# A change to a kernel

A Trainium2 kernel in Tile for eight cores. Each change is traced through the code before it is run; then its result is given, and at the end why.

## The inputs

From the reference program:

~~~python
D_MODEL = 1024
BATCH = 1
SEQ = 512
DEPTH = 1
N_MEM = 256
RMS_EPS = 1e-6
GN_EPS = 1e-5
ATT_HEADS = 8
ATT_HEAD_DIM = 64
ATT_WIDTH = ATT_HEADS * ATT_HEAD_DIM
ROT_DIM = ATT_HEAD_DIM // 4
ROPE_THETA = 500000.0
DILATED_PATTERNS = ((128, 1), (512, 4), (2048, 16))
RET_HEADS = 4
RET_HEAD_DIM = 128
RET_WIDTH = RET_HEADS * RET_HEAD_DIM
RET_CHUNK = 128
RET_ROPE_THETA = 10000.0
MIX_WIDTH = ATT_WIDTH + RET_WIDTH
IN_PROJ_WIDTH = 3 * ATT_WIDTH + 4 * RET_WIDTH
XATT_HEADS = 4
XATT_HEAD_DIM = D_MODEL // XATT_HEADS
FFN_HIDDEN = -(-(8 * D_MODEL) // (3 * 256)) * 256
kernel_name = "hymba_dilated_retention_hybrid_layer"
_drawn_inputs = setup_float32
def setup_float32(seed: int = 0) -> dict:
    key = jax.random.key(0)
    ks = jax.random.split(key, 20)
    def w(k, shape, fan_in):
        return jax.random.normal(k, shape, jnp.float32) * (fan_in ** -0.5)
    def gain(k, n):
        return 1.0 + 0.05 * jax.random.normal(k, (DEPTH, n), jnp.float32)
    return {
        "x": jax.random.normal(ks[0], (BATCH, SEQ, D_MODEL), jnp.float32),
        "mem": jax.random.normal(ks[1], (BATCH, N_MEM, D_MODEL), jnp.float32),
        "pre_mix_g": gain(ks[2], D_MODEL),
        "post_mix_g": gain(ks[3], D_MODEL),
        "w_in": w(ks[4], (DEPTH, D_MODEL, IN_PROJ_WIDTH), D_MODEL),
        "attn_gn_g": gain(ks[5], ATT_WIDTH),
        "ret_gn_g": gain(ks[6], RET_WIDTH),
        "w_out": w(ks[7], (DEPTH, MIX_WIDTH, D_MODEL), MIX_WIDTH),
        "pre_mem_g": gain(ks[8], D_MODEL),
        "post_mem_g": gain(ks[9], D_MODEL),
        "mem_norm_g": gain(ks[10], D_MODEL),
        "w_q_mem": w(ks[11], (DEPTH, D_MODEL, D_MODEL), D_MODEL),
        "w_kv_mem": w(ks[12], (DEPTH, D_MODEL, 2 * D_MODEL), D_MODEL),
        "w_o_mem": w(ks[13], (DEPTH, D_MODEL, D_MODEL), D_MODEL),
        "pre_ffn_g": gain(ks[14], D_MODEL),
        "post_ffn_g": gain(ks[15], D_MODEL),
        "w_gate_up": w(ks[16], (DEPTH, D_MODEL, 2 * FFN_HIDDEN), D_MODEL),
        "w_down": w(ks[17], (DEPTH, FFN_HIDDEN, D_MODEL), FFN_HIDDEN),
    }
def setup_float32(seed=0):
    import zlib
    import numpy as np
    out = dict(_drawn_inputs(seed))
    spreads = {}
    factors = {'ret_gn_g': 2.731}
    for name, (base, spread) in spreads.items():
        noise = np.random.default_rng([zlib.crc32(name.encode()), seed]).standard_normal(out[name].shape)
        drawn = base * np.exp(spread * noise) if base else spread * noise
        out[name] = __import__('jax').numpy.asarray(drawn.astype(out[name].dtype))
    for name, factor in factors.items():
        out[name] = (out[name] * factor).astype(out[name].dtype)
    return out
def setup_inputs():
    return {k: jnp.asarray(v).astype(jnp.bfloat16) for k, v in setup_float32(0).items()}
~~~

## The kernel

This version passes the check below.

~~~python
import math
import ml_dtypes
import numpy as np
import concourse.bass as bass
from concourse import mybir
from concourse.libnrt import PhysicalAddress
from concourse.replica_groups import get_dma_mask_from_physical, logical_to_physical_core_id
F32 = mybir.dt.float32
BF = mybir.dt.bfloat16
AF = mybir.ActivationFunctionType
OP = mybir.AluOpType
AX = mybir.AxisListType
GROUPS = [list(range(8))]
def input_shard_spec():
    return {"w_down": (None, ("core_a", "core_b", "hbm"), None)}
def _tables():
    p = np.arange(128)
    pos = (np.arange(4)[None, :] * 128 + p[:, None]).astype(np.float64)
    ident = np.eye(128)
    causal = (p[None, :] >= p[:, None]).astype(np.float64)
    inv = 10000.0 ** (-(np.arange(0, 128, 2) / 128.0))
    ang = pos[:, :, None] * inv
    cosr = np.cos(ang).reshape(128, 256)
    sinr = np.sin(ang).reshape(128, 256)
    inva = 500000.0 ** (-(np.arange(0, 16, 2) / 16.0))
    anga = pos[:, :, None] * inva
    ca, sa = np.cos(anga), np.sin(anga)
    acos = np.repeat(np.concatenate([ca, ca], -1)[:, :, None, :], 2, axis=2).reshape(128, 128)
    asin = np.repeat(np.concatenate([-sa, sa], -1)[:, :, None, :], 2, axis=2).reshape(128, 128)
    bfa = np.concatenate([acos, asin], 1).astype(ml_dtypes.bfloat16)
    bfb = np.concatenate([causal, cosr, sinr], 1).astype(ml_dtypes.bfloat16)
    delta = 384 + p[:, None] - np.arange(512)[None, :]
    c = ((delta >= 0) & (delta <= 128)).astype(int) + ((delta >= 0) & (delta % 4 == 0)) + ((delta >= 0) & (delta % 16 == 0))
    amask = np.where(c > 0, 8.0 * np.log(np.maximum(c, 1)), -1e30).astype(np.float32)
    gam = np.zeros((4, 128, 8), np.float32)
    for h in range(4):
        lg = math.log(1.0 - 2.0 ** (-5.0 - h))
        gam[h, :, 0:4] = 4e-5 * np.exp(-2.0 * lg * pos)
        gam[h, :, 4:8] = np.exp(-lg * pos) * 128 ** -0.5
    return ident.astype(ml_dtypes.bfloat16), bfa, bfb, amask, gam
def kernel(tc, ins, outs):
    nc = tc.nc
    out = outs[0]
    V, S, G, T = nc.vector, nc.scalar, nc.gpsimd, nc.tensor
    ident_np, bfa_np, bfb_np, amask_np, gam_np = _tables()
    ident_d = nc.inline_tensor(ident_np, name="c_ident")
    bfa_d = nc.inline_tensor(bfa_np, name="c_bfa")
    bfb_d = nc.inline_tensor(bfb_np, name="c_bfb")
    amask_d = nc.inline_tensor(amask_np, name="c_amask")
    gam_d = nc.inline_tensor(gam_np, name="c_gam")
    dma = nc.sync.dma_start
    pid = nc.sync.partition_id()
    c64 = nc.sync.snap(pid * 64)
    oth64 = nc.sync.snap(((pid // 2) * 2 + 1 - pid % 2) * 64)
    hd = nc.sync.snap(pid // 2)
    c128 = nc.sync.snap(hd * 128)
    h256 = nc.sync.snap(hd * 256)
    c352 = nc.sync.snap(pid * 352)
    ET = mybir.EngineType
    with tc.sbuf_pool(name="sb", bufs=1) as sb, tc.sbuf_pool(name="wk", bufs=2) as wk, tc.psum_pool(name="ps", bufs=1) as ps:
        def B(i, shape, dt=F32):
            return ps.tile(shape, dt, tag=f"b{i}", name=f"b{i}")
        yA = sb.tile([128, 8, 64], BF, name="yA")
        GK = ((0, 4), (1, 5), (2, 6, 3, 7))
        GA = [sb.tile([128, len(ks), 8, 128], BF, name=f"GA{i}") for i, ks in enumerate(GK)]
        VOA = sb.tile([128, 8, 1024], BF, name="VOA")
        hA = [sb.tile([128, 2, 8, 64], BF, name=f"hA{i}") for i in range(4)]
        RA = sb.tile([128, 8, 64], F32, name="RA")
        pA = [sb.tile([128, 8, w], BF, name=f"pA{i}") for i, w in enumerate((256, 128, 128))]
        oA = [sb.tile([128, 8, 256], BF, name=f"oA{i}") for i in range(2)]
        every = [yA, GA[0], VOA, *hA, RA, *pA[0:2], *oA, pA[2], GA[1], GA[2]]
        for t in oA:
            G.memset(t[:], 0.0)
        with tc.collective(replica_groups=GROUPS, shared_outs=[e[:] for e in every], sems=len(every)) as cc, tc.manual_schedule(engines={ET.PE, ET.Pool, ET.Activation, ET.DVE}):
            def send(i, src, **kw):
                inc = cc.remote_dma_broadcast_einops(every[i][:], src, remote_sem=cc.sems[i], **kw)
                cc.wait_inc(cc.sems[i], inc, acquire=[every[i][:]])
            grow = sb.tile([128, 128], BF, name="grow")
            grow2 = sb.tile([128, 128], BF, name="grow2")
            V.memset(grow[:], 0.0)
            V.memset(grow2[:], 0.0)
            nhalf = sb.tile([128, 8], F32, name="nhalf")
            V.memset(nhalf[:], -0.5)
            ones1 = sb.tile([1, 64], BF, name="ones1")
            V.memset(ones1[:], 1.0)
            warm = sb.tile([128, 512], BF, name="warm")
            V.memset(warm[:], 0.0)
            ident = sb.tile([128, 128], BF, name="ident")
            S.dma_start(out=ident[:], in_=ident_d[:, :])
            S.dma_start(out=grow[0:8, :], in_=ins["pre_mix_g"][0, :].rearrange("(k p) -> k p", p=128))
            x_sb = sb.tile([128, 4, 1024], BF, tag="a8", name="x_sb")
            dma(out=x_sb[:, 0, :], in_=ins["x"][0, 0:128, :])
            for t in range(1, 4):
                dma(out=x_sb[:, t, :], in_=ins["x"][0, t * 128:(t + 1) * 128, :])
            win = ins["w_in"][0].rearrange("(k p) (j c) -> p k j c", p=128, c=512)
            watt = sb.tile([128, 8, 192], BF, tag="d3", name="watt")
            for j in range(3):
                dma(out=watt[:, :, j * 64:(j + 1) * 64], in_=win[:, :, j, bass.ds(c64, 64)])
            bfa = sb.tile([128, 256], BF, name="bfa")
            dma(out=bfa[:], in_=bfa_d[:, :])
            acos = bfa[:, 0:128].rearrange("p (t j f) -> p t j f", t=4, j=2)
            asin = bfa[:, 128:256].rearrange("p (t j f) -> p t j f", t=4, j=2)
            wret = sb.tile([128, 8, 448], BF, tag="c7", name="wret")
            def load_wret(kc):
                ks = slice(kc * 4, kc * 4 + 4)
                dma(out=wret[:, ks, 0:128], in_=win[:, ks, 3, bass.ds(c128, 128)])
                dma(out=wret[:, ks, 128:256], in_=win[:, ks, 4, bass.ds(c128, 128)])
                dma(out=wret[:, ks, 256:320], in_=win[:, ks, 5, bass.ds(c64, 64)])
                dma(out=wret[:, ks, 320:384], in_=win[:, ks, 5, bass.ds(oth64, 64)])
                dma(out=wret[:, ks, 384:448], in_=win[:, ks, 6, bass.ds(c64, 64)])
            load_wret(0)
            amask = sb.tile([128, 512], F32, name="amask")
            dma(out=amask[:], in_=amask_d[:, :])
            load_wret(1)
            mem = sb.tile([128, 1024], BF, tag="e2", name="mem")
            dma(out=mem[:], in_=ins["mem"][0, bass.ds((pid % 2) * 128, 128), :])
            gmem = sb.tile([128, 1024], BF, name="gmem")
            dma(out=gmem[:], in_=ins["mem_norm_g"][0:1, :].to_broadcast([128, 1024]))
            bfb = sb.tile([128, 640], BF, name="bfb")
            dma(out=bfb[:], in_=bfb_d[:, :])
            causal = bfb[:, 0:128]
            cosr = bfb[:, 128:384].rearrange("p (t f) -> p t f", t=4)
            sinr = bfb[:, 384:640].rearrange("p (t f) -> p t f", t=4)
            wkv = sb.tile([128, 8, 512], BF, tag="a8", name="wkv")
            wkv_v = ins["w_kv_mem"][0].rearrange("(k p) (j c) -> p k j c", p=128, c=1024)
            def load_wkv(j):
                for kc in range(2):
                    ks = slice(kc * 4, kc * 4 + 4)
                    dma(out=wkv[:, ks, j * 256:(j + 1) * 256], in_=wkv_v[:, ks, j, bass.ds(h256, 256)])
            load_wkv(0)
            wq = sb.tile([128, 8, 256], BF, name="wq")
            wq_v = ins["w_q_mem"][0].rearrange("(k p) c -> p k c", p=128)
            for kc in range(2):
                ks = slice(kc * 4, kc * 4 + 4)
                dma(out=wq[:, ks, :], in_=wq_v[:, ks, bass.ds(h256, 256)])
            gam = sb.tile([128, 8], F32, name="gam")
            dma(out=gam[:], in_=gam_d[bass.ds(hd, 1), :, :].rearrange("o p f -> (o p) f"))
            for i, n in enumerate(["mem_norm_g", "pre_mem_g", "pre_ffn_g"]):
                dma(out=grow2[i * 8:(i + 1) * 8, :], in_=ins[n][0, :].rearrange("(k p) -> k p", p=128))
            dma(out=grow2[24:25, 0:64], in_=ins["attn_gn_g"][:, bass.ds(c64, 64)])
            dma(out=grow2[24:25, 64:128], in_=ins["ret_gn_g"][:, bass.ds(c64, 64)])
            load_wkv(1)
            wo = sb.tile([128, 2, 1024], BF, name="wo")
            wo_v = ins["w_o_mem"][0, bass.ds(h256, 256), :].rearrange("(k p) c -> p k c", p=128)
            for k in range(2):
                dma(out=wo[:, k, :], in_=wo_v[:, k, :])
            xown = sb.tile([128, 512], BF, name="xown")
            for n in range(2):
                dma(out=xown[n * 64:(n + 1) * 64, :], in_=ins["x"][0, bass.ds(c64, 64), n * 512:(n + 1) * 512])
            prow = sb.tile([1, 3, 1024], BF, name="prow")
            for i, nme in enumerate(["post_mix_g", "post_mem_g", "post_ffn_g"]):
                dma(out=prow[:, i, :], in_=ins[nme][0:1, :])
            wout = sb.tile([128, 8, 1024], BF, name="wout")
            for rc_ in range(4):
                for b in range(2):
                    dma(out=wout[b * 64:(b + 1) * 64, rc_ * 2:rc_ * 2 + 2, :], in_=ins["w_out"][0, b * 512 + rc_ * 128:b * 512 + rc_ * 128 + 128, :].rearrange("(r p) c -> p r c", p=64))
            def rsq(ssum, n, eps, name, w=1):
                v = sb.tile([128, w], F32, name=name + "v")
                r = sb.tile([128, w], F32, name=name)
                V.tensor_scalar(v[:], ssum, 1.0 / n, eps, OP.mult, OP.add)
                G.tensor_tensor(r[:], v[:], nhalf[:, 0:w], OP.pow)
                return r, v
            dummy = sb.tile([1, 8], F32, name="dummy")
            V.memset(dummy[:], 1.0)
            epsc = sb.tile([128, 1], F32, name="epsc")
            V.memset(epsc[:], 1e-6)
            def act_set(func):
                S.activation(dummy[:], dummy[:], func)
            def std(ssum, eps, name):
                d = sb.tile([128, 1], F32, name=name)
                S.activation(d[:], ssum, AF.Sqrt, scale=1.0 / 1024, bias=eps)
                return d
            def fill(n, bank):
                wps = B(bank, [128, 512])
                for _ in range(n):
                    T.matmul(wps[:], warm[:, 0:128], warm[:], start=True, stop=True)
            def gk(i, w):
                return gcol[:, i * 8:(i + 1) * 8].unsqueeze(2).to_broadcast([128, 8, w])
            fill(6, 5)
            gcol = sb.tile([128, 40], F32, name="gcol")
            ss1 = sb.tile([128, 4], F32, name="ss1")
            rstd1 = sb.tile([128, 4], F32, name="rstd1")
            xT = sb.tile([128, 8, 512], BF, tag="b8", name="xT")
            attP = [B(i, [128, 2, 256]) for i in range(2)]
            retP = [B(2 + i, [128, 512]) for i in range(3)]
            def att_proj(t):
                for k in range(8):
                    T.matmul(attP[t // 2][:, t % 2, 0:192], xT[:, k, t * 128:(t + 1) * 128], watt[:, k, :], start=(k == 0), stop=(k == 7))
            def ret_proj(t, ks):
                for k in ks:
                    T.matmul(retP[t][:, 0:448], xT[:, k, t * 128:(t + 1) * 128], wret[:, k, :], start=(k == 0), stop=(k == 7))
            c0, c1 = range(4), range(4, 8)
            gps = B(3, [128, 8], BF)
            T.transpose(gps[:], grow[0:8, :], ident[0:8, 0:8])
            V.tensor_copy(gcol[:, 0:8], gps[:])
            for t in range(4):
                junk = wk.tile([128, 1024], BF, tag="junk", name="junk")
                S.activation(junk[:], x_sb[:, t, :], AF.Square, accum_out=ss1[:, t:t + 1])
                if t == 0:
                    for hh in range(2):
                        xp = B(6 + hh, [128, 4, 128], BF)
                        for k in range(4):
                            T.transpose(xp[:, k, :], x_sb[:, 0, (hh * 4 + k) * 128:(hh * 4 + k + 1) * 128], ident[:])
                        V.tensor_tensor(xT[:, hh * 4:hh * 4 + 4, 0:128], xp[:], gcol[:, hh * 4:hh * 4 + 4].unsqueeze(2).to_broadcast([128, 4, 128]), OP.mult)
                else:
                    xp = B((6, 4, 6, 7)[t], [128, 8, 128], BF)
                    for k in range(8):
                        T.transpose(xp[:, k, :], x_sb[:, t, k * 128:(k + 1) * 128], ident[:])
                    V.tensor_tensor(xT[:, :, t * 128:(t + 1) * 128], xp[:], gk(0, 128), OP.mult)
                if t in (1, 2):
                    fill(2, 5)
                sv = wk.tile([128, 1], F32, name="sv")
                G.tensor_scalar(sv[:], ss1[:, t:t + 1], 1.0 / 1024, 1e-6, OP.mult, OP.add)
                G.tensor_tensor(rstd1[:, t:t + 1], sv[:], nhalf[:, 0:1], OP.pow)
            retP.append(B(5, [128, 512]))
            aqkv = sb.tile([128, 4, 192], BF, name="aqkv")
            for tp in range(2):
                for t in (tp * 2, tp * 2 + 1):
                    att_proj(t)
                for t in (tp * 2, tp * 2 + 1):
                    S.activation(aqkv[:, t, :], attP[tp][:, t % 2, 0:192], AF.Copy, scale=rstd1[:, t:t + 1])
            ret_proj(0, c0)
            ret_proj(1, c0)
            qk8 = aqkv[:, :, 0:128].rearrange("p t (j f) -> p t j f", j=2)
            ta = wk.tile([128, 4, 2, 16], F32, name="ta")
            tb = wk.tile([128, 4, 2, 16], F32, name="tb")
            V.tensor_tensor(ta[:], qk8[:, :, :, 0:16], acos, OP.mult)
            V.tensor_tensor(tb[:, :, :, 0:8], qk8[:, :, :, 8:16], asin[:, :, :, 0:8], OP.mult)
            V.tensor_tensor(tb[:, :, :, 8:16], qk8[:, :, :, 0:8], asin[:, :, :, 8:16], OP.mult)
            V.tensor_tensor(qk8[:, :, :, 0:16], ta[:], tb[:], OP.add)
            aTp = B(6, [128, 4, 128], BF)
            for t in range(4):
                T.transpose(aTp[:, t, :], aqkv[:, t, 0:128], ident[:])
            ret_proj(2, c0)
            ret_proj(3, range(2))
            aqT = sb.tile([64, 512], BF, name="aqT")
            akT = sb.tile([64, 512], BF, name="akT")
            V.tensor_copy(aqT[:], aTp[0:64].rearrange("p t f -> p (t f)"))
            S.copy(akT[:], aTp[64:128].rearrange("p t f -> p (t f)"))
            ssm = sb.tile([128, 1], F32, name="ssm")
            memn = sb.tile([128, 1024], BF, tag="f2", name="memn")
            junk = wk.tile([128, 1024], BF, tag="junk", name="junk")
            S.activation(junk[:], mem[:], AF.Square, accum_out=ssm[:])
            G.tensor_tensor(gmem[:], mem[:], gmem[:], OP.mult)
            vm = sb.tile([128, 1], F32, name="vm")
            rstm = sb.tile([128, 1], F32, name="rstm")
            G.tensor_scalar(vm[:], ssm[:], 1.0 / 1024, 1e-6, OP.mult, OP.add)
            G.tensor_tensor(rstm[:], vm[:], nhalf[:, 0:1], OP.pow)
            y_sb = sb.tile([128, 4, 128], BF, name="y_sb")
            amx = sb.tile([128, 4], F32, name="amx")
            anb = sb.tile([128, 4], F32, name="anb")
            al = sb.tile([128, 4], F32, name="al")
            aO = B(7, [128, 4, 64])
            ape, apT = {}, {}
            def att_s(t):
                n = (t + 1) * 128
                asp = B(t % 2, [128, 512])
                T.matmul(asp[:, 0:n], aqT[:, t * 128:(t + 1) * 128], akT[:, 0:n], start=True, stop=True)
                sm = wk.tile([128, 512], F32, tag="sm", name="sm")
                V.tensor_tensor_reduce(sm[:, 0:n], asp[:, 0:n], amask[:, 512 - n:512], 1.0, -3e38, OP.add, OP.max, amx[:, t:t + 1])
                V.tensor_scalar(anb[:, t:t + 1], amx[:, t:t + 1], -0.125, None, OP.mult)
                ape[t] = wk.tile([128, 512], BF, name=f"pe{t % 2}")
                S.activation(ape[t][:, 0:n], sm[:, 0:n], AF.Exp, bias=anb[:, t:t + 1], scale=0.125, accum_out=al[:, t:t + 1])
            def att_t(t0):
                n = 2 * t0 + 3
                pTp = B(6 if t0 == 0 else 1, [128, 7, 128], BF)
                pT = wk.tile([128, 7, 128], BF, name="pT")
                i = 0
                for t in (t0, t0 + 1):
                    for J in range(t + 1):
                        T.transpose(pTp[:, i, :], ape[t][:, J * 128:(J + 1) * 128], ident[:])
                        apT[t, J] = pT[:, i, :]
                        i += 1
                apT[t0] = (pT, pTp, n)
            def att_tc(t0):
                pT, pTp, n = apT[t0]
                (S.copy if t0 else V.tensor_copy)(pT[:, 0:n], pTp[:, 0:n])
            def att_o(t):
                for J in range(t + 1):
                    T.matmul(aO[:, t, :], apT[t, J], aqkv[:, J, 128:192], start=(J == 0), stop=(J == t))
            rsb = sb.tile([128, 4, 448], BF, name="rsb")
            rrot = sb.tile([128, 4, 2, 128], BF, name="rrot")
            rc = [wk.tile([128, 2, 2, 2, 64], BF, name="rc") for _ in range(2)]
            rs = [wk.tile([128, 2, 2, 2, 64], BF, name="rs") for _ in range(2)]
            def ret_ev(t):
                S.activation(rsb[:, t, :], retP[t][:, 0:448], AF.Copy, scale=rstd1[:, t:t + 1])
            def ret_rope(tp):
                t0 = tp * 2
                q4 = rsb[:, t0:t0 + 2, 0:256].rearrange("p t (a f) -> p t a f", a=4)
                cb = cosr[:, t0:t0 + 2, :].unsqueeze(2).to_broadcast([128, 2, 4, 64])
                sbc = sinr[:, t0:t0 + 2, :].unsqueeze(2).to_broadcast([128, 2, 4, 64])
                V.tensor_tensor(rc[tp][:].rearrange("p t j h f -> p t (j h) f"), q4, cb, OP.mult)
                V.tensor_tensor(rs[tp][:].rearrange("p t j h f -> p t (j h) f"), q4, sbc, OP.mult)
                rc4 = rc[tp][:].rearrange("p t j h f -> p (t j) h f")
                rs4 = rs[tp][:].rearrange("p t j h f -> p (t j) h f")
                ro = rrot[:, t0:t0 + 2].rearrange("p t j (h f) -> p (t j) h f", h=2)
                V.tensor_tensor(ro[:, :, 0, :], rc4[:, :, 0, :], rs4[:, :, 1, :], OP.subtract)
                V.tensor_tensor(ro[:, :, 1, :], rc4[:, :, 1, :], rs4[:, :, 0, :], OP.add)
            att_s(0)
            att_s(1)
            ret_proj(3, range(2, 4))
            att_s(2)
            att_s(3)
            ret_proj(0, c1)
            pair = sb.tile([128, 256], F32, name="pair")
            G.tensor_tensor(pair[:, 0:128].rearrange("p (a f) -> p a f", a=2), ident[:, 0:64].unsqueeze(1).to_broadcast([128, 2, 64]), ident[:, 64:128].unsqueeze(1).to_broadcast([128, 2, 64]), OP.add)
            G.tensor_tensor(pair[:, 128:256].rearrange("p (a f) -> p a f", a=4), pair[:, 0:32].unsqueeze(1).to_broadcast([128, 4, 32]), pair[:, 32:64].unsqueeze(1).to_broadcast([128, 4, 32]), OP.add)
            ret_proj(1, c1)
            ret_ev(0)
            att_t(0)
            att_tc(0)
            ret_ev(1)
            ret_proj(2, c1)
            ret_ev(2)
            V.tensor_scalar(memn[:], gmem[:], rstm[:], None, OP.mult)
            ret_rope(0)
            ret_proj(3, c1)
            ret_ev(3)
            rT = [B(2 + j, [128, 4, 128], BF) for j in range(2)]
            def ret_t(tp):
                for t in (tp * 2, tp * 2 + 1):
                    for j in range(2):
                        T.transpose(rT[j][:, t, :], rrot[:, t, j, :], ident[:])
            wqT = sb.tile([128, 2, 1024], BF, name="wqT")
            def wq_t(d, bank):
                wp = B(bank, [128, 8, 128], BF)
                for k in range(8):
                    T.transpose(wp[:, k, :], wq[:, k, d * 128:(d + 1) * 128], ident[:])
                return wp
            def wq_c(wp, d, hh, copy):
                copy(wqT[:, d, hh * 512:(hh + 1) * 512], wp[:, hh * 4:hh * 4 + 4, :].rearrange("p k f -> p (k f)"))
            mTp = B(0, [128, 8, 128], BF)
            for k in range(8):
                T.transpose(mTp[:, k, :], memn[:, k * 128:(k + 1) * 128], ident[:])
            ret_t(0)
            att_t(2)
            ret_rope(1)
            memT = sb.tile([128, 8, 128], BF, name="memT")
            for hh in range(2):
                S.copy(memT[:, hh * 4:hh * 4 + 4, :], mTp[:, hh * 4:hh * 4 + 4, :])
            rqT = sb.tile([128, 512], BF, name="rqT")
            rkT = sb.tile([128, 512], BF, name="rkT")
            S.copy(rqT[:, 0:256], rT[0][:, 0:2].rearrange("p t f -> p (t f)"))
            S.copy(rkT[:, 0:256], rT[1][:, 0:2].rearrange("p t f -> p (t f)"))
            att_o(0)
            att_o(1)
            wp0 = wq_t(0, 6)
            wp1 = wq_t(1, 4)
            wq_c(wp0, 0, 0, V.tensor_copy)
            ret_t(1)
            V.tensor_copy(rqT[:, 256:512], rT[0][:, 2:4].rearrange("p t f -> p (t f)"))
            V.tensor_copy(rkT[:, 256:512], rT[1][:, 2:4].rearrange("p t f -> p (t f)"))
            rth = sb.tile([128, 4, 64], F32, name="rth")
            S.activation(rth[:], rsb[:, :, 384:448], AF.Tanh, scale=0.5)
            att_tc(2)
            rgs = sb.tile([128, 4, 64], F32, name="rgs")
            G.tensor_tensor(rgs[:], rth[:], rsb[:, :, 384:448], OP.mult)
            G.tensor_tensor(rgs[:], rgs[:], rsb[:, :, 384:448], OP.add)
            kvp = B(5, [128, 4, 128])
            kvT = sb.tile([128, 4, 128], BF, name="kvT")
            def kv_mm(d):
                for k in range(8):
                    T.matmul(kvp[:, d, :], wkv[:, k, d * 128:(d + 1) * 128], memT[:, k, :], start=(k == 0), stop=(k == 7))
            kv_mm(0)
            rST = sb.tile([128, 4, 512], BF, name="rST")
            wq_c(wp0, 0, 1, V.tensor_copy)
            for J, bk in enumerate((0, 2, 3, 6)):
                sp = B(bk, [128, 512])
                n = 512 - 128 * J
                T.matmul(sp[:, 0:n], rkT[:, J * 128:(J + 1) * 128], rqT[:, J * 128:512], start=True, stop=True)
                V.scalar_tensor_tensor(rST[:, J, J * 128:(J + 1) * 128], sp[:, 0:128], gam[:, 4 + J:5 + J], causal, OP.mult, OP.mult)
                if J < 3:
                    S.activation(rST[:, J, (J + 1) * 128:512], sp[:, 128:n], AF.Copy, scale=gam[:, 4 + J:5 + J])
            kv_mm(1)
            att_o(2)
            att_o(3)
            asq = wk.tile([128, 4, 64], F32, name="asq")
            S.activation(asq[:], aO[:], AF.Square)
            S.copy(kvT[:, 0:2], kvp[:, 0:2])
            wq_c(wp1, 1, 0, V.tensor_copy)
            wq_c(wp1, 1, 1, S.copy)
            ass = sb.tile([128, 4], F32, name="ass")
            V.tensor_reduce(ass[:], asq[:], AX.X, OP.add)
            al2 = sb.tile([128, 4], F32, name="al2")
            V.scalar_tensor_tensor(al2[:], al[:], 1e-6, al[:], OP.mult, OP.mult)
            av = sb.tile([128, 4], F32, name="av")
            V.scalar_tensor_tensor(av[:], ass[:], 1.0 / 64, al2[:], OP.mult, OP.add)
            ars = sb.tile([128, 4], F32, name="ars")
            G.tensor_tensor(ars[:], av[:], nhalf[:, 0:4], OP.pow)
            rO = [B(b, [128, 2, 128]) for b in (0, 2)]
            rst = sb.tile([128, 4, 6], F32, name="rst")
            rmv = sb.tile([128, 4, 2], F32, name="rmv")
            rve = sb.tile([128, 4], F32, name="rve")
            rrs = sb.tile([128, 4], F32, name="rrs")
            rn = sb.tile([128, 4, 64], F32, name="rn")
            for tp in range(2):
                t0 = tp * 2
                for t in (t0, t0 + 1):
                    for J in range(t + 1):
                        T.matmul(rO[tp][:, t - t0, :], rST[:, J, t * 128:(t + 1) * 128], rsb[:, J, 256:384], start=(J == 0), stop=(J == t))
                for t in (t0, t0 + 1):
                    V.bn_stats(rst[:, t, :], rO[tp][:, t - t0, :])
                for t in (t0, t0 + 1):
                    V.bn_aggr(rmv[:, t, :], rst[:, t, :])
                V.scalar_tensor_tensor(rve[:, t0:t0 + 2], rmv[:, t0:t0 + 2, 1], 4.0, gam[:, t0:t0 + 2], OP.mult, OP.add)
                G.tensor_tensor(rrs[:, t0:t0 + 2], rve[:, t0:t0 + 2], nhalf[:, 0:2], OP.pow)
            Gm_ = sb.tile([128, 8, 128], BF, tag="e2", name="Gm")
            Gm = [Gm_[:, 0:2], Gm_[:, 2:4], Gm_[:, 4:8]]
            gp = [B(b, [128, 4, 128]) for b in (6, 4)]
            for hh, kset in enumerate(((0, 4, 1, 5), (2, 6, 3, 7))):
                for i, kk in enumerate(kset):
                    for d in range(2):
                        T.matmul(gp[hh][:, i, :], wqT[:, d, kk * 128:(kk + 1) * 128], kvT[:, d, :], start=(d == 0), stop=(d == 1))
            S.copy(Gm[0], gp[0][:, 0:2])
            send(1, Gm[0], repeat="R p k m -> S p k R m")
            kv_mm(2)
            kv_mm(3)
            for t in range(4):
                V.scalar_tensor_tensor(rn[:, t, :], rO[t // 2][:, t % 2, 0:64], rmv[:, t, 0:1], rgs[:, t, :], OP.subtract, OP.mult)
            for t in range(4):
                S.activation(y_sb[:, t, 0:64], aO[:, t, :], AF.Copy, scale=ars[:, t:t + 1])
            V.tensor_tensor(y_sb[:, :, 64:128], rn[:], rrs[:].unsqueeze(2).to_broadcast([128, 4, 64]), OP.mult)
            gps2 = B(1, [128, 64], BF)
            T.transpose(gps2[:, 0:25], grow2[0:25, :], ident[0:25, 0:25])
            S.copy(gcol[:, 8:33], gps2[:, 0:25])
            yTp = B(3, [128, 4, 128], BF)
            for t in range(4):
                T.transpose(yTp[:, t, :], y_sb[:, t, :], ident[:])
            yT = sb.tile([128, 512], BF, name="yT")
            V.tensor_scalar(yT[:], yTp[:].rearrange("p t f -> p (t f)"), gcol[:, 32:33], None, OP.mult)
            send(0, yT[:].rearrange("p (s f) -> p s f", s=8), rearrange="R p S f -> S p R f")
            S.copy(kvT[:, 2:4], kvp[:, 2:4])
            S.copy(Gm[1], gp[0][:, 2:4])
            S.copy(Gm[2], gp[1][:])
            for i in (1, 2):
                send(12 + i, Gm[i], repeat="R p k m -> S p k R m")
            VOm = sb.tile([128, 1024], BF, tag="f2", name="VOm")
            for hh in range(2):
                vp = B((1, 6)[hh], [128, 512])
                for d in range(2):
                    T.matmul(vp[:], kvT[:, 2 + d, :], wo[:, d, hh * 512:(hh + 1) * 512], start=(d == 0), stop=(d == 1))
                (V.tensor_copy if hh else S.copy)(VOm[:, hh * 512:(hh + 1) * 512], vp[:])
            send(2, VOm[:], repeat="R p c -> S p R c")
            def square_sum(src, w=256):
                jk = wk.tile([128, w], BF, name=f"jk{w}")
                s1 = wk.tile([128, 1], F32, name="s1")
                S.activation(jk[:], src, AF.Square, accum_out=s1[:])
                return s1
            def pair_sum(parts, bank, pr=0):
                tot = B(bank, [128, 1])
                for i, s1 in enumerate(parts):
                    T.matmul(tot[:], pair[:, pr * 128:(pr + 1) * 128], s1[:], start=(i == 0), stop=(i == len(parts) - 1))
                return tot
            def row_mm(banks, groups, lhs, rhs):
                ya = [B(b, [128, 256]) for b in banks]
                for g in groups:
                    for ch in range(2):
                        for r in g:
                            for n in range(2):
                                T.matmul(ya[ch][n * 64:(n + 1) * 64, :], lhs(r), rhs(r, n * 512 + ch * 256), start=(r == groups[0][0]), stop=(r == groups[-1][-1]))
                return ya
            def post_add(ya, i, res, nm, mid):
                tmp = wk.tile([128, 512], F32, tag="sm", name="ptmp")
                xn = sb.tile([128, 512], BF, name=nm)
                sq = [square_sum(ya[0][:])]
                V.tensor_tensor(tmp[:, 0:256], ya[0][:], gpost[:, i, 0:256], OP.mult)
                sq.append(square_sum(ya[1][:]))
                fill(2, 5)
                tot = pair_sum(sq, 6)
                sd = std(tot[:], epsc[:], nm + "r")
                mid()
                V.tensor_tensor(tmp[:, 256:512], ya[1][:], gpost[:, i, 256:512], OP.mult)
                V.reciprocal(sd[:], sd[:])
                for ch in range(2):
                    V.scalar_tensor_tensor(xn[:, ch * 256:(ch + 1) * 256], tmp[:, ch * 256:(ch + 1) * 256], sd[:], res[:, ch * 256:(ch + 1) * 256], OP.mult, OP.add)
                return xn
            gpost = sb.tile([128, 2, 512], BF, name="gpost")
            gpostq = sb.tile([128, 256], BF, name="gpostq")
            def gain(i, bank):
                gq = B(bank, [128, 512])
                for n in range(2):
                    T.matmul(gq[n * 64:(n + 1) * 64, :], ones1[:], prow[:, i, n * 512:(n + 1) * 512], start=True, stop=True)
                S.copy(gpost[:, i, :], gq[:])
            gain(0, 3)
            act_set(AF.Sqrt)
            ya = row_mm((6, 7), [list(range(8))], lambda r: yA[:, r, :], lambda r, c: wout[:, r, c:c + 256])
            gq4 = B(0, [128, 256])
            def gains():
                gain(1, 3)
                for q in range(4):
                    T.matmul(gq4[q * 32:(q + 1) * 32, :], ones1[:, 0:32], prow[:, 2, q * 256:(q + 1) * 256], start=True, stop=True, tile_position=(0, q * 32))
                fill(3, 5)
            x1 = post_add(ya, 0, xown, "x1", gains)
            wgu = sb.tile([128, 8, 2, 352], BF, name="wgu")
            x1T = sb.tile([128, 4, 2, 64], BF, name="x1T")
            sq = []
            for i in range(2):
                x1Tp = B((4, 1)[i], [128, 2, 2, 64], BF)
                for c in range(2):
                    T.transpose(x1Tp[:, c].rearrange("p n f -> p (n f)"), x1[:, (i * 2 + c) * 128:(i * 2 + c + 1) * 128], ident[:])
                V.tensor_tensor(x1T[:, i * 2:i * 2 + 2], x1Tp[:], gcol[:, 16:24].rearrange("p (n c) -> p c n", c=4)[:, i * 2:i * 2 + 2].unsqueeze(3).to_broadcast([128, 2, 2, 64]), OP.mult)
                sq.append(square_sum(x1[:, i * 256:(i + 1) * 256]))
            V.tensor_copy(wgu[0:1, 0, 0, 0:1], x1[0:1, 0:1])
            V.tensor_copy(wgu[0:1, 4, 0, 0:1], x1[0:1, 0:1])
            wgu_v = ins["w_gate_up"][0].rearrange("(k p) (j c) -> p k j c", p=128, c=2816)
            for kc in range(2):
                ks = slice(kc * 4, kc * 4 + 4)
                for j in range(2):
                    dma(out=wgu[:, ks, j, :], in_=wgu_v[:, ks, j, bass.ds(c352, 352)])
            S.copy(gpostq[:], gq4[:])
            act_set(AF.Exp)
            scp = [B((2, 3)[h], [128, 256]) for h in range(2)]
            def score(h, i):
                for j, k in enumerate(GK[i]):
                    for hp in range(2):
                        T.matmul(scp[h][hp * 64:(hp + 1) * 64], x1T[:, k % 4, k // 4, :], GA[i][:, j, hp * 4 + h * 2:hp * 4 + h * 2 + 2, :].rearrange("p r m -> p (r m)"), start=(i == 0 and j == 0), stop=(i == 2 and j == 3))
            for i in range(2):
                for h in range(2):
                    score(h, i)
            tot = pair_sum(sq, 6)
            score(0, 2)
            score(1, 2)
            r2, _ = rsq(tot[:], 1024, 1e-6, "r2")
            r2s = sb.tile([128, 1], F32, name="r2s")
            V.tensor_scalar(r2s[:], r2[:], 1.0 / 16, None, OP.mult)
            fill(5, 5)
            cmx = sb.tile([128, 2], F32, name="cmx")
            cnb = sb.tile([128, 2], F32, name="cnb")
            cl = sb.tile([128, 2], F32, name="cl")
            crl = sb.tile([128, 2], F32, name="crl")
            cp = sb.tile([128, 2, 256], BF, name="cp")
            cT = sb.tile([128, 4, 2, 64], BF, name="cT")
            for h in range(2):
                V.tensor_reduce(cmx[:, h:h + 1], scp[h][:], AX.X, OP.max)
                V.tensor_scalar(cnb[:, h:h + 1], cmx[:, h:h + 1], r2s[:], -1.0, OP.mult, OP.mult)
                S.activation(cp[:, h, :], scp[h][:], AF.Exp, bias=cnb[:, h:h + 1], scale=r2s[:], accum_out=cl[:, h:h + 1])
            for h in range(2):
                V.reciprocal(crl[:, h:h + 1], cl[:, h:h + 1])
                V.tensor_scalar(cp[:, h, :], cp[:, h, :], crl[:, h:h + 1], None, OP.mult)
                cTp = B((1, 4)[h], [128, 2, 2, 64], BF)
                for b in range(2):
                    T.transpose(cTp[:, b].rearrange("p n f -> p (n f)"), cp[:, h, b * 128:(b + 1) * 128], ident[:])
                (V.tensor_copy if h else S.copy)(cT[:, 2 * h:2 * h + 2], cTp[:])
                if h == 0:
                    act_set(AF.Sqrt)
                    fill(2, 5)
            ya = row_mm((0, 7), [[0, 4, 1, 5], [2, 6, 3, 7]], lambda r: cT[:, r % 4, r // 4, :], lambda r, c: VOA[:, r, c:c + 256])
            x2 = post_add(ya, 1, x1, "x2", lambda: fill(4, 5))
            hT = [sb.tile([128, 2, 64], BF, name=f"hT{i}") for i in range(4)]
            sq = []
            for c in range(4):
                hTp = B((4, 1, 2, 3)[c], [128, 2, 64], BF)
                T.transpose(hTp[:].rearrange("p n f -> p (n f)"), x2[:, c * 128:(c + 1) * 128], ident[:])
                V.tensor_tensor(hT[c][:], hTp[:], gcol[:, 24 + c:32:4].unsqueeze(2).to_broadcast([128, 2, 64]), OP.mult)
                send(3 + c, hT[c][:], repeat="R p n f -> S p n R f")
                if c % 2:
                    sq.append(square_sum(x2[:, (c - 1) * 128:(c + 1) * 128]))
            fill(2, 7)
            tot = pair_sum(sq, 6)
            r3, _ = rsq(tot[:], 1024, 1e-6, "r3")
            fill(1, 7)
            x2q = [sb.tile([128, 256], BF, name=f"x2q{i}") for i in range(2)]
            for hf in range(2):
                for q in range(4):
                    dma(out=x2q[hf][q * 32:(q + 1) * 32, :], in_=x2[(q // 2) * 64 + hf * 32:(q // 2) * 64 + hf * 32 + 32, (q % 2) * 256:(q % 2) * 256 + 256])
            wd = sb.tile([128, 3, 1024], BF, tag="c7", name="wd")
            V.tensor_copy(wd[0:1, 0, 0:1], hT[3][0:1, 0, 0:1])
            V.tensor_copy(wd[0:1, 2, 0:1], hT[3][0:1, 0, 0:1])
            dma(out=wd[:, 0:2, :], in_=ins["w_down"][0, 0:256, :].rearrange("(k p) c -> p k c", p=128))
            dma(out=wd[0:96, 2, :], in_=ins["w_down"][0, 256:352, :])
            RAh = RA[:].rearrange("p r (h f) -> p h r f", h=2)
            hid = sb.tile([128, 3, 2, 8, 32], BF, tag="d3", name="hid")
            gu = [[B(ht * 2 + j, [128, 8, 2, 32]) for j in range(2)] for ht in range(3)]
            def up_mm(cs, ht):
                w = 128 if ht < 2 else 96
                for j in range(2):
                    for c in cs:
                        for n in range(2):
                            T.matmul(gu[ht][j][0:w].rearrange("p r h f -> p (r h f)"), wgu[:, n * 4 + c, j, ht * 128:ht * 128 + w], hA[c][:, n].rearrange("p r f -> p (r f)"), start=(c == 0 and n == 0), stop=(c == 3 and n == 1))
            for ht in range(3):
                up_mm((0,), ht)
            Rp = B(7, [128, 64])
            T.matmul(Rp[:], r3[0:64, :].to_broadcast([64, 128]), pair[0:64, 0:64], start=True, stop=True)
            act_set(AF.Tanh)
            Rm = sb.tile([128, 64], F32, name="Rm")
            V.tensor_copy(Rm[:], Rp[:])
            send(7, Rm[:], repeat="R p f -> S p R f")
            for ht in range(3):
                up_mm((1,), ht)
            for ht in range(3):
                up_mm((2, 3), ht)
                w = 128 if ht < 2 else 96
                gv, uv = [gu[ht][j][0:w].rearrange("p r h f -> p h r f") for j in range(2)]
                parts = [(0, 2)] if ht < 2 else [(0, 1), (1, 2)]
                gt = wk.tile([128, 2, 8, 32], F32, tag="junk", name="gt")
                th = wk.tile([128, 2, 8, 32], F32, tag="sm", name="th")
                gw = wk.tile([128, 2, 8, 32], F32, name="gw")
                for a, b in parts:
                    V.tensor_tensor(gt[0:w, a:b], gv[:, a:b], RAh[0:w, a:b], OP.mult)
                    S.activation(th[0:w, a:b], gt[0:w, a:b], AF.Tanh, scale=0.5)
                for a, b in parts:
                    V.tensor_tensor(gw[0:w, a:b], gt[0:w, a:b], uv[:, a:b], OP.mult)
                    V.scalar_tensor_tensor(hid[0:w, ht, a:b], th[0:w, a:b], 1.0, gw[0:w, a:b], OP.add, OP.mult)
            part_ = sb.tile([128, 2, 8, 256], BF, tag="b8", name="part")
            part = [part_[:, i] for i in range(2)]
            dps = [[B(b, [128, 2, 256]) for b in (6, 7, 0, 1)], None]
            def down_mm(hf, sp_, s2, hts):
                for ht in hts:
                    w = 128 if ht < 2 else 96
                    for q in range(4):
                        T.matmul(dps[hf][sp_][q * 32:(q + 1) * 32, s2, :], hid[0:w, ht, hf, sp_ * 2 + s2, :], wd[0:w, ht, q * 256:(q + 1) * 256], start=(ht == 0), stop=(ht == 2), tile_position=(0, q * 32))
            for sp_ in range(4):
                down_mm(0, sp_, 0, (0, 1))
            def stats():
                tot = B(2, [128, 2])
                eps4 = sb.tile([128, 2], F32, name="eps4")
                for hf in range(2):
                    s1 = square_sum(x2q[hf][:], 256)
                    T.matmul(tot[:, hf:hf + 1], pair[:, 128:256], s1[:], start=True, stop=True)
                act_set(AF.Sqrt)
                V.tensor_scalar(eps4[:], tot[:], 4e-6 / 1024, 4e-12, OP.mult, OP.add)
                return eps4
            for hf in range(2):
                if hf:
                    dps[1] = [B(b, [128, 2, 256]) for b in (3, 2, 4, 5)]
                for sp_ in range(4):
                    down_mm(hf, sp_, 0, (0, 1, 2) if hf else (2,))
                    down_mm(hf, sp_, 1, (0, 1, 2))
                    if hf == 0 and sp_ == 0:
                        eps4 = stats()
                    pc = S.copy if sp_ % 2 == hf else V.tensor_copy
                    pc(part[hf][:, sp_ * 2:sp_ * 2 + 2, :], dps[hf][sp_][:])
                if hf == 0:
                    send(8, part[0], rearrange="R p S f -> S p R f")
                else:
                    for ch in range(2):
                        send((9, 12)[ch], part[1][:, :, ch * 128:ch * 128 + 128], rearrange="R p S f -> S p R f")
            for hf in range(2):
                w = 256 >> hf
                y4 = [B(6 + hf - ch, [128, w]) for ch in range(hf + 1)]
                src = [pA[0]] if hf == 0 else pA[1:]
                s1 = []
                for ch in range(hf + 1):
                    for r in range(8):
                        T.matmul(y4[ch][:], ident[:], src[ch][:, r, :], start=(r == 0), stop=(r == 7))
                    s1.append(square_sum(y4[ch][:], w))
                if hf == 0:
                    fill(2, 2)
                tot = pair_sum(s1, hf, 1)
                if hf == 0:
                    fill(3, 2)
                sd = std(tot[:], eps4[:, hf:hf + 1], f"r4{hf}")
                tmp = wk.tile([128, 256], F32, tag="sm", name="tmp4")
                for ch in range(hf + 1):
                    V.tensor_tensor(tmp[:, ch * w:ch * w + w], y4[ch][:], gpostq[:, ch * w:ch * w + w], OP.mult)
                V.reciprocal(sd[:], sd[:])
                x3 = sb.tile([128, 256], BF, name=f"x3{hf}")
                V.scalar_tensor_tensor(x3[:], tmp[:], sd[:], x2q[hf][:], OP.mult, OP.add)
                for arm in tc.SwitchCoreId([ET.Pool]):
                    rank = arm.logical % 8
                    chip = [logical_to_physical_core_id(arm.logical - rank + q, arm.node_id_4) for q in range(8)]
                    dst = PhysicalAddress.from_phys(chip[0], node_id=arm.node_id_4)
                    mask = [get_dma_mask_from_physical(q, chip[0]) for q in chip]
                    cc.remote_dma(oA[hf][:, rank, :], x3[:], remote_sem=cc.sems[10 + hf], pid=dst.pnc, routing_id=dst.rid, dma_engine_mask=mask[rank])
                    if rank == 0:
                        cc.wait_inc(cc.sems[10 + hf], sum(bin(m).count("1") for m in mask), acquire=[oA[hf][:]])
                for q in range(4):
                    dma(out=out[0, :, q * 256:(q + 1) * 256].rearrange("(r h p) f -> h p r f", h=2, p=32)[hf], in_=oA[hf][q * 32:(q + 1) * 32, :, :])
~~~

## The check

Each version is built for the chip and then run in the instruction-level simulator with its race detector on. The run must end, and the outputs must be finite and agree with the reference within bounds. A version can fail by a data race, a semaphore race, a deadlock, NaN or inf, wrong values, a read of memory that it has not written, or a refusal by the build. The simulator fills memory that was never written with NaN and refuses most reads of bytes that still belong to an earlier tile. Tile gives a tile its slot at its first write; tiles of one tag take their slots in the order in which the code first writes them, while other ready work may be reordered; a deadlock over slots is found when the kernel is built.

## Change 1, to the kernel above

~~~diff
--- before.py
+++ after.py
@@ -61,7 +61,7 @@
         def B(i, shape, dt=F32):
             return ps.tile(shape, dt, tag=f"b{i}", name=f"b{i}")
         yA = sb.tile([128, 8, 64], BF, name="yA")
-        GK = ((0, 4), (1, 5), (2, 6, 3, 7))
+        GK = ((0,), (4, 1, 5), (2, 6, 3, 7))
         GA = [sb.tile([128, len(ks), 8, 128], BF, name=f"GA{i}") for i, ks in enumerate(GK)]
         VOA = sb.tile([128, 8, 1024], BF, name="VOA")
         hA = [sb.tile([128, 2, 8, 64], BF, name=f"hA{i}") for i in range(4)]
@@ -121,6 +121,8 @@
             causal = bfb[:, 0:128]
             cosr = bfb[:, 128:384].rearrange("p (t f) -> p t f", t=4)
             sinr = bfb[:, 384:640].rearrange("p (t f) -> p t f", t=4)
+            gam = sb.tile([128, 8], F32, name="gam")
+            dma(out=gam[:], in_=gam_d[bass.ds(hd, 1), :, :].rearrange("o p f -> (o p) f"))
             wkv = sb.tile([128, 8, 512], BF, tag="a8", name="wkv")
             wkv_v = ins["w_kv_mem"][0].rearrange("(k p) (j c) -> p k j c", p=128, c=1024)
             def load_wkv(j):
@@ -133,27 +135,27 @@
             for kc in range(2):
                 ks = slice(kc * 4, kc * 4 + 4)
                 dma(out=wq[:, ks, :], in_=wq_v[:, ks, bass.ds(h256, 256)])
-            gam = sb.tile([128, 8], F32, name="gam")
-            dma(out=gam[:], in_=gam_d[bass.ds(hd, 1), :, :].rearrange("o p f -> (o p) f"))
-            for i, n in enumerate(["mem_norm_g", "pre_mem_g", "pre_ffn_g"]):
-                dma(out=grow2[i * 8:(i + 1) * 8, :], in_=ins[n][0, :].rearrange("(k p) -> k p", p=128))
-            dma(out=grow2[24:25, 0:64], in_=ins["attn_gn_g"][:, bass.ds(c64, 64)])
-            dma(out=grow2[24:25, 64:128], in_=ins["ret_gn_g"][:, bass.ds(c64, 64)])
             load_wkv(1)
             wo = sb.tile([128, 2, 1024], BF, name="wo")
             wo_v = ins["w_o_mem"][0, bass.ds(h256, 256), :].rearrange("(k p) c -> p k c", p=128)
             for k in range(2):
                 dma(out=wo[:, k, :], in_=wo_v[:, k, :])
+            wout = sb.tile([128, 8, 1024], BF, name="wout")
             xown = sb.tile([128, 512], BF, name="xown")
+            prow = sb.tile([1, 3, 1024], BF, name="prow")
+            tiny = [(grow2[i * 8:(i + 1) * 8, :], ins[n][0, :].rearrange("(k p) -> k p", p=128)) for i, n in enumerate(["mem_norm_g", "pre_mem_g", "pre_ffn_g"])]
+            tiny.append((grow2[24:25, 0:64], ins["attn_gn_g"][:, bass.ds(c64, 64)]))
+            tiny.append((grow2[24:25, 64:128], ins["ret_gn_g"][:, bass.ds(c64, 64)]))
+            for i, n in enumerate(["post_mix_g", "post_mem_g", "post_ffn_g"]):
+                tiny.append((prow[:, i, :], ins[n][0:1, :]))
             for n in range(2):
-                dma(out=xown[n * 64:(n + 1) * 64, :], in_=ins["x"][0, bass.ds(c64, 64), n * 512:(n + 1) * 512])
-            prow = sb.tile([1, 3, 1024], BF, name="prow")
-            for i, nme in enumerate(["post_mix_g", "post_mem_g", "post_ffn_g"]):
-                dma(out=prow[:, i, :], in_=ins[nme][0:1, :])
-            wout = sb.tile([128, 8, 1024], BF, name="wout")
+                tiny.append((xown[n * 64:(n + 1) * 64, :], ins["x"][0, bass.ds(c64, 64), n * 512:(n + 1) * 512]))
             for rc_ in range(4):
                 for b in range(2):
                     dma(out=wout[b * 64:(b + 1) * 64, rc_ * 2:rc_ * 2 + 2, :], in_=ins["w_out"][0, b * 512 + rc_ * 128:b * 512 + rc_ * 128 + 128, :].rearrange("(r p) c -> p r c", p=64))
+                    for o, i_ in tiny[:2] if rc_ < 1 else tiny[:1]:
+                        dma(out=o, in_=i_)
+                    tiny = tiny[2:] if rc_ < 1 else tiny[1:]
             def rsq(ssum, n, eps, name, w=1):
                 v = sb.tile([128, w], F32, name=name + "v")
                 r = sb.tile([128, w], F32, name=name)
@@ -345,9 +347,8 @@
             att_o(0)
             att_o(1)
             wp0 = wq_t(0, 6)
+            ret_t(1)
             wp1 = wq_t(1, 4)
-            wq_c(wp0, 0, 0, V.tensor_copy)
-            ret_t(1)
             V.tensor_copy(rqT[:, 256:512], rT[0][:, 2:4].rearrange("p t f -> p (t f)"))
             V.tensor_copy(rkT[:, 256:512], rT[1][:, 2:4].rearrange("p t f -> p (t f)"))
             rth = sb.tile([128, 4, 64], F32, name="rth")
@@ -361,9 +362,8 @@
             def kv_mm(d):
                 for k in range(8):
                     T.matmul(kvp[:, d, :], wkv[:, k, d * 128:(d + 1) * 128], memT[:, k, :], start=(k == 0), stop=(k == 7))
-            kv_mm(0)
             rST = sb.tile([128, 4, 512], BF, name="rST")
-            wq_c(wp0, 0, 1, V.tensor_copy)
+            wq_c(wp0, 0, 0, V.tensor_copy)
             for J, bk in enumerate((0, 2, 3, 6)):
                 sp = B(bk, [128, 512])
                 n = 512 - 128 * J
@@ -371,22 +371,12 @@
                 V.scalar_tensor_tensor(rST[:, J, J * 128:(J + 1) * 128], sp[:, 0:128], gam[:, 4 + J:5 + J], causal, OP.mult, OP.mult)
                 if J < 3:
                     S.activation(rST[:, J, (J + 1) * 128:512], sp[:, 128:n], AF.Copy, scale=gam[:, 4 + J:5 + J])
-            kv_mm(1)
             att_o(2)
             att_o(3)
+            kv_mm(0)
             asq = wk.tile([128, 4, 64], F32, name="asq")
             S.activation(asq[:], aO[:], AF.Square)
-            S.copy(kvT[:, 0:2], kvp[:, 0:2])
-            wq_c(wp1, 1, 0, V.tensor_copy)
-            wq_c(wp1, 1, 1, S.copy)
-            ass = sb.tile([128, 4], F32, name="ass")
-            V.tensor_reduce(ass[:], asq[:], AX.X, OP.add)
-            al2 = sb.tile([128, 4], F32, name="al2")
-            V.scalar_tensor_tensor(al2[:], al[:], 1e-6, al[:], OP.mult, OP.mult)
-            av = sb.tile([128, 4], F32, name="av")
-            V.scalar_tensor_tensor(av[:], ass[:], 1.0 / 64, al2[:], OP.mult, OP.add)
-            ars = sb.tile([128, 4], F32, name="ars")
-            G.tensor_tensor(ars[:], av[:], nhalf[:, 0:4], OP.pow)
+            wq_c(wp0, 0, 1, V.tensor_copy)
             rO = [B(b, [128, 2, 128]) for b in (0, 2)]
             rst = sb.tile([128, 4, 6], F32, name="rst")
             rmv = sb.tile([128, 4, 2], F32, name="rmv")
@@ -398,20 +388,34 @@
                 for t in (t0, t0 + 1):
                     for J in range(t + 1):
                         T.matmul(rO[tp][:, t - t0, :], rST[:, J, t * 128:(t + 1) * 128], rsb[:, J, 256:384], start=(J == 0), stop=(J == t))
+                if tp == 0:
+                    kv_mm(1)
+                    S.copy(kvT[:, 0:2], kvp[:, 0:2])
+                    wq_c(wp1, 1, 0, S.copy)
                 for t in (t0, t0 + 1):
                     V.bn_stats(rst[:, t, :], rO[tp][:, t - t0, :])
                 for t in (t0, t0 + 1):
                     V.bn_aggr(rmv[:, t, :], rst[:, t, :])
                 V.scalar_tensor_tensor(rve[:, t0:t0 + 2], rmv[:, t0:t0 + 2, 1], 4.0, gam[:, t0:t0 + 2], OP.mult, OP.add)
                 G.tensor_tensor(rrs[:, t0:t0 + 2], rve[:, t0:t0 + 2], nhalf[:, 0:2], OP.pow)
+                if tp == 0:
+                    ass = sb.tile([128, 4], F32, name="ass")
+                    V.tensor_reduce(ass[:], asq[:], AX.X, OP.add)
+                    al2 = sb.tile([128, 4], F32, name="al2")
+                    V.scalar_tensor_tensor(al2[:], al[:], 1e-6, al[:], OP.mult, OP.mult)
+                    av = sb.tile([128, 4], F32, name="av")
+                    V.scalar_tensor_tensor(av[:], ass[:], 1.0 / 64, al2[:], OP.mult, OP.add)
+                    ars = sb.tile([128, 4], F32, name="ars")
+                    G.tensor_tensor(ars[:], av[:], nhalf[:, 0:4], OP.pow)
+                    wq_c(wp1, 1, 1, V.tensor_copy)
             Gm_ = sb.tile([128, 8, 128], BF, tag="e2", name="Gm")
-            Gm = [Gm_[:, 0:2], Gm_[:, 2:4], Gm_[:, 4:8]]
+            Gm = [Gm_[:, 0:1], Gm_[:, 1:4], Gm_[:, 4:8]]
             gp = [B(b, [128, 4, 128]) for b in (6, 4)]
             for hh, kset in enumerate(((0, 4, 1, 5), (2, 6, 3, 7))):
                 for i, kk in enumerate(kset):
                     for d in range(2):
                         T.matmul(gp[hh][:, i, :], wqT[:, d, kk * 128:(kk + 1) * 128], kvT[:, d, :], start=(d == 0), stop=(d == 1))
-            S.copy(Gm[0], gp[0][:, 0:2])
+            S.copy(Gm[0], gp[0][:, 0:1])
             send(1, Gm[0], repeat="R p k m -> S p k R m")
             kv_mm(2)
             kv_mm(3)
@@ -430,7 +434,7 @@
             V.tensor_scalar(yT[:], yTp[:].rearrange("p t f -> p (t f)"), gcol[:, 32:33], None, OP.mult)
             send(0, yT[:].rearrange("p (s f) -> p s f", s=8), rearrange="R p S f -> S p R f")
             S.copy(kvT[:, 2:4], kvp[:, 2:4])
-            S.copy(Gm[1], gp[0][:, 2:4])
+            S.copy(Gm[1], gp[0][:, 1:4])
             S.copy(Gm[2], gp[1][:])
             for i in (1, 2):
                 send(12 + i, Gm[i], repeat="R p k m -> S p k R m")
@@ -483,6 +487,7 @@
                 S.copy(gpost[:, i, :], gq[:])
             gain(0, 3)
             act_set(AF.Sqrt)
+            fill(5, 5)
             ya = row_mm((6, 7), [list(range(8))], lambda r: yA[:, r, :], lambda r, c: wout[:, r, c:c + 256])
             gq4 = B(0, [128, 256])
             def gains():
@@ -514,12 +519,11 @@
                 for j, k in enumerate(GK[i]):
                     for hp in range(2):
                         T.matmul(scp[h][hp * 64:(hp + 1) * 64], x1T[:, k % 4, k // 4, :], GA[i][:, j, hp * 4 + h * 2:hp * 4 + h * 2 + 2, :].rearrange("p r m -> p (r m)"), start=(i == 0 and j == 0), stop=(i == 2 and j == 3))
-            for i in range(2):
-                for h in range(2):
+            for h in range(2):
+                for i in range(3):
                     score(h, i)
-            tot = pair_sum(sq, 6)
-            score(0, 2)
-            score(1, 2)
+                    if h == 0 and i == 1:
+                        tot = pair_sum(sq, 6)
             r2, _ = rsq(tot[:], 1024, 1e-6, "r2")
             r2s = sb.tile([128, 1], F32, name="r2s")
             V.tensor_scalar(r2s[:], r2[:], 1.0 / 16, None, OP.mult)
~~~

### Trace

1. The hunks, in diff order.
 - `GK` becomes `((0,), (4, 1, 5), (2, 6, 3, 7))`, so `GA[0]` holds 1 key block and `GA[1]` holds 3.
 - The `gam` tile and its DMA move ahead of `wkv`.
 - The small loads (`grow2`, `prow`, `xown`) become a list `tiny` interleaved with the `wout` DMAs.
 - `ret_t(1)` goes before `wp1 = wq_t(1, 4)`, and `wq_c(wp0, 0, 0, ...)` leaves that place.
 - `kv_mm(0)` and `wq_c(wp0, 0, 1, ...)` leave the place before the `rST` loop; `wq_c(wp0, 0, 0, ...)` takes it. Banks 5 and 6.
 - After the loop come `att_o(2)`, `att_o(3)`, `kv_mm(0)`, `asq`, then `wq_c(wp0, 0, 1, V.tensor_copy)`. The `kvT[:, 0:2]` copy, the `wp1` copies and the `ass` to `ars` chain leave.
 - They return inside the `tp` loop under `tp == 0`, with `kv_mm(1)`. Banks 4 and 5.
 - `Gm` is cut 0:1, 1:4, 4:8, and its copies follow.
 - `fill(5, 5)` is added before the first `row_mm`. Bank 5.
 - The score loop is reordered, with `pair_sum` on bank 6 in the middle.

2. `GK` and `Gm`. Is each gathered block the block that the score multiplies? `gp[0]` is filled in order (0, 4, 1, 5) and `gp[1]` in order (2, 6, 3, 7). `Gm[0]` takes `gp[0][:, 0:1]`, key 0; `Gm[1]` takes `gp[0][:, 1:4]`, keys 4, 1, 5; `Gm[2]` takes all of `gp[1]`. `every[1]` is `GA[0]` with shape [128, 1, 8, 128], `every[13]` is `GA[1]` with 3 blocks and `every[14]` is `GA[2]` with 4. `send(1, ...)` and `send(12 + i, ...)` for i = 1, 2 hit 1, 13 and 14. Shapes and keys agree.

3. `tiny`. Does any entry stay unsent? There are 3 + 2 + 3 + 2 = 10 entries. With `rc_ = 0`, two trips take 2 each, making 4; `rc_ = 1..3` give six trips of 1, making 6. All 10 are issued, the last at `rc_ = 3, b = 1`. `grow2` was cleared by `V.memset(grow2[:], 0.0)` earlier, and its loads overwrite rows 0 to 24 before `T.transpose(gps2[:, 0:25], ...)` in code order. `gam` is still loaded before its first reader in the `rST` loop. Tags are unchanged.

4. `ret_t(1)` before `wp1`. `rT` is on banks 2 and 3, and `wp1` is on bank 4, whose former tenant `retP[2]` was read last by `ret_ev(2)`, earlier in the code. `rrot` for tiles 2 and 3 was written by `ret_rope(1)`, also earlier. Nothing is caught here.

5. Bank 6 and `wp0`. `ps` is made with `bufs=1`, and `B(i, ...)` uses tag `b{i}`, so bank 6 has one slot. The tenants around the change, in code order, are `pTp` of `att_t(0)` (read by `att_tc(0)`, earlier), then `wp0 = wq_t(0, 6)`, then the `sp` of the loop `for J, bk in enumerate((0, 2, 3, 6))` at J = 3, then `gp[0]`.
 `wp0` has two readers: `wq_c(wp0, 0, 0, V.tensor_copy)`, reading `wp[:, 0:4, :]`, and `wq_c(wp0, 0, 1, V.tensor_copy)`, reading `wp[:, 4:8, :]`. Both are on the Vector engine. In the old code both stood before the loop. In the new code the first stands before it and the second after `asq`, past the loop.

6. The loop by hand. J = 0: `sp` on bank 0, former tenant `mTp`, read by two `S.copy` lines into `memT` earlier; it proceeds. J = 1: bank 2, former tenant `rT[0]`, read by `S.copy(rqT[:, 0:256], ...)` and `V.tensor_copy(rqT[:, 256:512], ...)`, both earlier; it proceeds. J = 2: bank 3, `rT[1]`, likewise released. J = 3: `sp` asks for `b6`. `T.matmul(sp[:, 0:n], ...)` with n = 128 is its first write and needs the slot of `wp0`, which is free only after every accessor, including `wq_c(wp0, 0, 1, ...)`.

7. Can that second copy run before the J = 3 matmul? The block is opened with `tc.manual_schedule(engines={ET.PE, ET.Pool, ET.Activation, ET.DVE})`, so the Vector and Tensor streams keep the order in which they are written. In the Vector stream, `V.scalar_tensor_tensor(rST[:, 3, 384:512], sp[:, 0:128], ...)` of J = 3 comes first, and the `wq_c(wp0, 0, 1, ...)` copy comes after. The Trainium skill's PSUM page states that the VectorE queue is strict FIFO, so the later copy cannot overtake a waiting one. The copy waits behind the J = 3 multiply; the multiply waits for the J = 3 matmul to fill `sp`; the matmul waits for the slot of `wp0`; the slot waits for the copy. The cycle has four edges and no outside event breaks it. Only one slot exists, so no second buffer helps.

8. Is there a way out through the Tensor stream? After the J = 3 matmul come `att_o(2)`, `att_o(3)` and `kv_mm(0)`; none of these reads `wp0` or frees bank 6. The `wp0` transposes are all complete earlier. The data of the copy is therefore ready, and only its place in the order blocks it.

9. Remaining places. Bank 4: `wq_c(wp1, 1, 0, S.copy)` and `wq_c(wp1, 1, 1, V.tensor_copy)` both stand before the `gp[1]` matmul on bank 4. Bank 5: `kvp` keeps its slot until `S.copy(kvT[:, 2:4], ...)`, ahead of the new `fill(5, 5)`. `kvT[:, 0:2]` is copied after `kv_mm(1)` and before the `gp` matmuls. `ars` is made before the `y_sb` activations. `rO` on banks 0 and 2 follows the last readers of `sp` at J = 0 and 1.

10. Score order. For h = 0, i = 0 and 1 run, then `pair_sum(sq, 6)`, then i = 2; h = 1 follows whole. `start` falls on i = 0, j = 0 and `stop` on i = 2, j = 3. `scp[0]` and `scp[1]` are on banks 2 and 3, and `tot` is on bank 6, whose former tile is read by `std`. The groups stay apart.

11. Weighing. The edits to `GK`, `tiny`, `Gm`, `fill` and the scores close. The moved `wq_c(wp0, 0, 1, V.tensor_copy)` leaves a reader of the only bank 6 slot behind an instruction that needs that slot's next tenant. With the written order held on both engines this cycle is certain, and it would be met when the slots are assigned at build time, before any value or race could show. The forecast is a deadlock over the slot of tag `b6`.

Verdict before the run: it deadlocks (chance of passing: 7 in 100).

### Result

The version deadlocked.

~~~text
concourse.bass_interp.DeadlockException: Deadlock detected!
Tile b6_531 (needed by I-532, InstMatmult from kernel.py::370) is waiting for a slot of tag 'b6' (without tag= or offset=, a tile's tag is its name) of pool 'ps' (bufs=1); all of that tag's slots are held by b6_485.
If the tiles on a line above must be live at the same time, raise bufs= for their tag or give some of them another tag.
Core 0, ins I-533, InstTensorScalarPtr from kernel.py::371 deadlocked waiting for instruction I-532, InstMatmult from kernel.py::370 to complete in instruction I-533
Core 0, ins I-534, InstMatmult from kernel.py::282 deadlocked waiting for instruction I-532, InstMatmult from kernel.py::370 to start in instruction I-534
Core 0, ins I-535, InstMatmult from kernel.py::282 deadlocked waiting for instruction I-534, InstMatmult from kernel.py::282 to start in instruction I-535
Core 0, ins I-536, InstMatmult from kernel.py::282 deadlocked waiting for instruction I-535, InstMatmult from kernel.py::282 to start in instruction I-536
Core 0, ins I-540, InstMatmult from kernel.py::282 deadlocked waiting for instruction I-539, InstMatmult from concourse/kernels
~~~

## Trying a fix

Step 7 found this fault. b6_485 is `wp0`, b6_531 the `sp` of J = 3; I-532 is its matmul at line 370, I-533 the multiply at 371, blocking the copy behind it. The message is cut after I-540. The last `wp0` copy must precede I-532.

~~~diff
--- before.py
+++ after.py
@@ -366,4 +366,6 @@
             wq_c(wp0, 0, 0, V.tensor_copy)
             for J, bk in enumerate((0, 2, 3, 6)):
+                if J == 3:
+                    wq_c(wp0, 0, 1, V.tensor_copy)
                 sp = B(bk, [128, 512])
                 n = 512 - 128 * J
@@ -377,5 +379,4 @@
             asq = wk.tile([128, 4, 64], F32, name="asq")
             S.activation(asq[:], aO[:], AF.Square)
-            wq_c(wp0, 0, 1, V.tensor_copy)
             rO = [B(b, [128, 2, 128]) for b in (0, 2)]
             rst = sb.tile([128, 4, 6], F32, name="rst")
~~~

The second `wp0` copy now stands in the Vector stream after the J = 2 multiply and before J = 3, so it needs only transposes already issued, and bank 6 is released for `sp`. No tile or space is added. Banks 0, 2, 3, 4 and 5 have their last readers ahead of each next tenant. The deadlock may have hidden a fault in the interleaved loads or the regrouped sends, but their keys and counts agree. Chance of passing: 91 in 100.

The patched version passed the check.

The run confirms that the slot of `b6` is freed once the second `wp0` copy stands ahead of the J = 3 multiply, and no second fault appeared; the patched version was not run on a chip. The patch cures the fault. It gives up the copy's place after the `rST` loop, so the J = 3 multiply now follows that copy on Vector. Placing the copy ahead of the loop would also remove the ring.

## Why change 1 failed

The deciding rule, shown by the message, is that a tile's first write waits for a free slot of its tag, and `ps` has `bufs=1`. Before the change, both `wp0` copies stood ahead of the loop, so the slot's last reader never stood behind its next tenant.

The build stops while ordering instructions, so no program exists and nothing reaches a chip.

The trace in hindsight. The forecast of a deadlock over `b6` was right, by the right cause. Steps 5 to 7 decided it, and they hold. The recounts hold too: 4 + 6 = 10 `tiny` loads, and `GA` blocks of 1, 3 and 4. The result confirms the written order in step 7 for the Tensor engine, since the message shows later matmuls waiting for earlier ones to start. The printed lines stop before the copy, so the Vector order rests on the code and on the repair, which moved only that copy. Steps 2, 3, 9 and 10, on other hunks, are borne out only so far as the patched version, which keeps those hunks, passed; no run tested them alone.

To carry over. When a copy out of a one-slot PSUM tile is moved later under a manual schedule, list that tag's next tenant and check that the copy still stands before every instruction on its own engine that waits, directly or through another engine, for that tenant's first write.
